# A change to a kernel

A Trainium2 kernel in Tile. Each change is traced through the code before it is run; then its result is given, and at the end why.

## The inputs

From the reference program:

~~~python
D_MODEL = 1024
BATCH = 1
SEQ = 1024
DEPTH = 1
DEC_BATCH = 8
DEC_SEQ = 1
PAST_LEN = 8192
PAGE_SIZE = 128
N_META = 16
D_MIX = D_MODEL
HG_WIDTH = D_MIX // 2
HG_HEAD_DIM = 128
HG_HEADS = HG_WIDTH // HG_HEAD_DIM
HG_CHUNK = 64
SSM_WIDTH = D_MIX - HG_WIDTH
SSM_HEAD_DIM = 64
SSM_HEADS = SSM_WIDTH // SSM_HEAD_DIM
SSM_GROUPS = 2
SSM_STATE = 128
SSM_CHUNK = 128
CONV_WIDTH = 4
CONV_DIM = SSM_WIDTH + 2 * SSM_GROUPS * SSM_STATE
D_FF = 2816
D_IN_PROJ = 4 * HG_WIDTH + SSM_WIDTH + CONV_DIM + SSM_HEADS
SPLITS = (HG_WIDTH, 2 * HG_WIDTH, 3 * HG_WIDTH, 4 * HG_WIDTH,
          4 * HG_WIDTH + SSM_WIDTH, 4 * HG_WIDTH + SSM_WIDTH + CONV_DIM)
EPS = 1e-6
kernel_name = 'hymba_hgrn2_mamba2_macaron_step'
_drawn_inputs = setup_inputs
def setup_inputs(seed: int = 0) -> dict:
    key = jax.random.key(seed)
    ks = jax.random.split(key, 32)
    f32 = jnp.float32
    def nrm(k, shape, scale):
        return scale * jax.random.normal(k, shape, f32)
    L = DEPTH
    dt0 = jnp.exp(jax.random.uniform(ks[20], (L, SSM_HEADS), f32, math.log(1e-3), math.log(1e-1)))
    return {
        'x_prompt': nrm(ks[0], (BATCH, SEQ, D_MODEL), 1.0),
        'x_sample': nrm(ks[1], (DEC_BATCH, DEC_SEQ, D_MODEL), 1.0),
        'state_hgrn': nrm(ks[2], (L, DEC_BATCH, HG_HEADS, HG_HEAD_DIM, HG_HEAD_DIM), 0.3),
        'state_ssm': nrm(ks[3], (L, DEC_BATCH, SSM_HEADS, SSM_HEAD_DIM, SSM_STATE), 0.1),
        'state_conv': nrm(ks[4], (L, DEC_BATCH, CONV_WIDTH - 1, CONV_DIM), 1.0),
        'meta_tokens': nrm(ks[5], (N_META, D_MODEL), 1.0),
        'lb_logits': nrm(ks[6], (L + 1, HG_WIDTH), 0.5),
        'norm_ffn1': 1.0 + nrm(ks[7], (L, D_MODEL), 0.02),
        'w_ffn1_gate': nrm(ks[8], (L, D_MODEL, D_FF), D_MODEL ** -0.5),
        'w_ffn1_up': nrm(ks[9], (L, D_MODEL, D_FF), D_MODEL ** -0.5),
        'w_ffn1_down': nrm(ks[10], (L, D_FF, D_MODEL), D_FF ** -0.5),
        'norm_mix': 1.0 + nrm(ks[11], (L, D_MODEL), 0.02),
        'w_in': nrm(ks[12], (L, D_MODEL, D_IN_PROJ), D_MODEL ** -0.5),
        'hg_norm': 1.0 + nrm(ks[13], (L, HG_WIDTH), 0.02),
        'conv_w': nrm(ks[14], (L, CONV_WIDTH, CONV_DIM), CONV_WIDTH ** -0.5),
        'conv_b': nrm(ks[15], (L, CONV_DIM), 0.01),
        'dt_bias': dt0 + jnp.log(-jnp.expm1(-dt0)),
        'a_log': jnp.log(jax.random.uniform(ks[21], (L, SSM_HEADS), f32, 1.0, 16.0)),
        'd_skip': 1.0 + nrm(ks[16], (L, SSM_HEADS), 0.1),
        'ssm_norm': 1.0 + nrm(ks[17], (L, SSM_WIDTH), 0.02),
        'w_out': nrm(ks[18], (L, D_MIX, D_MODEL), D_MIX ** -0.5),
        'norm_ffn2': 1.0 + nrm(ks[19], (L, D_MODEL), 0.02),
        'w_ffn2_gate': nrm(ks[22], (L, D_MODEL, D_FF), D_MODEL ** -0.5),
        'w_ffn2_up': nrm(ks[23], (L, D_MODEL, D_FF), D_MODEL ** -0.5),
        'w_ffn2_down': nrm(ks[24], (L, D_FF, D_MODEL), D_FF ** -0.5),
        'norm_final': 1.0 + nrm(ks[25], (D_MODEL,), 0.02),
    }
def setup_inputs(seed=0):
    import zlib
    import numpy as np
    out = dict(_drawn_inputs(seed))
    spreads = {}
    factors = {'norm_ffn1': 4.262,
     'hg_norm': 8.0,
     'conv_b': 4.043,
     'ssm_norm': 5.452,
     'norm_ffn2': 8.0,
     'norm_final': 2.804}
    for name, (base, spread) in spreads.items():
        noise = np.random.default_rng([zlib.crc32(name.encode()), seed]).standard_normal(out[name].shape)
        drawn = base * np.exp(spread * noise) if base else spread * noise
        out[name] = __import__('jax').numpy.asarray(drawn.astype(out[name].dtype))
    for name, factor in factors.items():
        out[name] = (out[name] * factor).astype(out[name].dtype)
    return out
~~~

## The kernel

This version passes the check below. Parts that the changes do not touch are left out, as marked.

~~~python
# ... lines 1 to 5 stand in the diff
from concourse.masks import make_identity
from concourse._compat import with_exitstack
F32 = mybir.dt.float32
F32R = mybir.dt.float32r
U8 = mybir.dt.uint8
AF = mybir.ActivationFunctionType
ALU = mybir.AluOpType
PSUM = bass.MemoryType.PSUM
DRAM = bass.MemoryType.DRAM
P = 128
D = 1024
KT = D // P
NM = 16
SEQ = 1024
TP = NM + SEQ
NS = 8
T = TP + NS
DFF = 2816
EPS = 1e-6
Q = T // 4
CHUNKS = [(0, 350), (350, 350), (700, 348)]
CW = 350
SW = 1056
NH = 4
SLOTS = {"u": 30, "s": 8}
NC = 9
CT = [(128 * c, 128) for c in range(8)] + [(1024, 16)]
LEVELS = [1, 2, 4, 8, 16, 32, 64]
C_Q, C_F, C_I, C_G, C_Z, C_X, C_DT = 0, 512, 1024, 1536, 2048, 2560, 3584
class Pack:
    def __init__(self, K, tag="s"):
        self.K = K
        self.tag = tag
        self.left = 0
    def tile(self, shape, dt=F32):
        n = 1
        for s in shape[1:]:
            n *= s
        if n > self.left:
            self.cur = self.K.slot(self.tag)
            self.left = SW
        t = self.cur[: shape[0], SW - self.left : SW - self.left + n]
        self.left -= n
        if len(shape) == 3:
            t = t.rearrange("p (a b) -> p a b", a=shape[1])
        elif len(shape) == 4:
            t = t.rearrange("p (a b c) -> p a b c", a=shape[1], b=shape[2])
        return t
class Core:
    def __init__(self, ctx, tc):
        self.nc = tc.nc
        self.tc = tc
        ent = ctx.enter_context
        self.const = ent(tc.tile_pool(name="const", bufs=1))
# ... lines 60 to 71 stand in the diff
    def slot(self, tag, w=SW, dt=F32):
        t = self.big.tile([P, SW], dt, tag=tag, name=self.uid(tag), bufs=SLOTS[tag])
        return t[:, :w]
    def t(self, w=CW):
        t = self.tmp.tile([P, 2 * Q], F32, tag="t", name=self.uid("t"), bufs=9)
        return t[:, :w]
    def raw(self, w=512):
        t = self.tmp.tile([P, 512], F32, tag="r", name=self.uid("r"), bufs=8)
        return t[:, :w]
    def psum2(self):
# ... lines 82 to 87 stand in the diff
            return t[:, 0]
        t, self.half = self.half, None
        return t[:, 1]
    def psm(self):
        return self.mis.tile([P, 512], F32, tag="mis", name=self.uid("mis"))
    def pack(self, tag="s"):
        return Pack(self, tag)
    def ws(self, dt=F32R):
        return self.wsp.tile([P, 1024], dt, tag="ws", name=self.uid("ws"))
    def weights(self, ap):
        n, c = 512 // ap.shape[-1], ap.shape[-1]
        out = []
        for part in [ap[:, b] for b in range(ap.shape[1])] if len(ap.shape) == 4 else [ap[:, k : k + n] for k in range(0, ap.shape[1], n)]:
            raw = self.raw()
            self.nc.sync.dma_start(raw.rearrange("p (k c) -> p k c", k=n), part)
            out.append(self.split_w(raw))
        return [[t[:, 512 * i + k * c : 512 * i + k * c + c] for t in out for k in range(n)] for i in range(2)]
    def split_w(self, raw, t=None):
        t = self.ws() if t is None else t
        w = raw.shape[1]
        self.split(raw, t[:, :w], t[:, 512 : 512 + w])
        return t
    def split(self, src, hi, lo):
        self.nc.scalar.copy(hi, src)
        self.nc.vector.tensor_sub(lo, src, hi.bitcast(F32))
    def mm3(self, ps, whi, wlo, xhi, xlo, first, last, more=False):
        mm = self.nc.tensor.matmul
        mm(ps, whi, xhi, start=first, stop=False, skip_group_check=more)
        mm(ps, whi, xlo, start=False, stop=False, skip_group_check=more)
        mm(ps, wlo, xhi, start=False, stop=last, skip_group_check=more)
    def rstd(self, out, ps, w, after=None):
        nc = self.nc
        if after is not None:
            with self.tc.issue_after(after.ins):
                ld = nc.scalar.preload_act_table_set("natural_log_exp_and_others")
            with self.tc.issue_after(ld.ins):
                return self.rstd(out, ps, w)
        r = self.t(w)
        q = self.t(w)
        nc.scalar.activation(q, ps, AF.Ln, bias=self.eps)
        nc.scalar.activation(r, q, AF.Exp, scale=-0.5, bias=self.lna)
        nc.vector.scalar_tensor_tensor(q, r, -1.0, r, ALU.mult, ALU.mult)
        nc.vector.scalar_tensor_tensor(q, ps, EPS, q, ALU.add, ALU.mult)
        nc.vector.scalar_tensor_tensor(out, q, 3.0 * 2.0 ** (-2.0 / 3.0), r, ALU.add, ALU.mult)
def rstd_wide(K, v, r, after):
    nc = K.nc
    with K.tc.issue_after(after.ins):
        ld = nc.scalar.preload_act_table_set("natural_log_exp_and_others")
    with K.tc.issue_after(ld.ins):
        parts = [(v[:, s : s + T // 2], r[:, s : s + T // 2]) for s in (0, T // 2)]
        for vp, rp in parts:
            nc.scalar.activation(rp, vp, AF.Ln)
        for vp, rp in parts:
            nc.scalar.activation(rp, rp, AF.Exp, scale=-0.5, bias=K.lna)
        nc.vector.tensor_mul(v, v, r)
        nc.vector.scalar_tensor_tensor(v, v, -1.0, r, ALU.mult, ALU.mult)
        nc.vector.scalar_tensor_tensor(r, v, 3.0 * 2.0 ** (-2.0 / 3.0), r, ALU.add, ALU.mult)
class Norm:
    def __init__(self, K, h, spread=None):
        self.K, self.h, self.spread = K, h, spread
        self.rt = {}
        self.sq = {}
    def r(self, q):
        if self.spread:
            return self.spread.quarter(q)
        return self.rt[q // 2][:, (q % 2) * Q : (q % 2) * Q + Q]
    def add(self, k, q):
        K = self.K
        hs = self.h[k][:, q * Q : q * Q + Q]
        if q not in self.sq:
            self.sq[q] = K.t(Q)
            self.an = K.nc.scalar.activation(self.sq[q], hs, AF.Square)
        else:
            t = K.t(Q)
            self.an = K.nc.scalar.activation(t, hs, AF.Square)
            K.nc.gpsimd.tensor_add(self.sq[q], self.sq[q], t)
    def end(self, q, table=True):
        K = self.K
        if not self.spread and q // 2 not in self.rt:
            self.rt[q // 2] = K.t(2 * Q)
        ps = K.psm()
        K.nc.tensor.matmul(ps[:, :Q], K.ones[D], self.sq[q], start=True, stop=True)
        K.rstd(self.r(q), ps[:, :Q], Q, self.an if table else None)
class Spread:
    def __init__(self, K):
        self.K = K
        self.t = None
    def tile(self):
        if self.t is None:
            self.t = self.K.slot("u", T)
        return self.t
    def quarter(self, q):
        return self.tile()[:, q * Q : q * Q + Q]
# ... lines 181 to 183 left out
    K.xhi, K.xlo = ([K.slot("u", T, F32R) for k in range(KT)] for i in range(2))
def plain_x(K, norm, wcol, q):
    cs = slice(q * Q, q * Q + Q)
    xn = {}
    def job(k):
        if k < KT:
            xn[k] = K.t(Q)
# ... lines 191 to 196 left out
class Blocks:
    def __init__(self, K, half):
        self.K, self.half = K, half
# ... lines 200 to 203 left out
    def scaled(self, h, wcol, ps):
        for p in ps:
            k0, n = {1: (0, 0), 7: (0, 1), 2: (4, 0), 3: (4, 1)}[p]
            q = 2 * self.half + n
            t = self.new(p)
            for k in range(4):
                self.K.nc.scalar.activation(t[:, k * Q : k * Q + Q], h[k0 + k][:, q * Q : q * Q + Q], AF.Identity, scale=wcol[:, k0 + k : k0 + k + 1])
# ... lines 211 to 224 left out
def proj(K, wh, wl, evac, chunks=(0, 1, 2)):
    for c in chunks:
        c0, w = CHUNKS[c]
        ps = K.psum()[:, :w]
# ... lines 229 to 235 left out
class Steps:
    def __init__(self):
        self.steps = []
        self.at = {}
    def before(self, i, fn):
        self.at.setdefault(max(i, 0), []).append(fn)
    def add(self, mm, post=None):
        self.steps.append((mm, post))
# ... lines 244 to 255 left out
        self.K, self.n = K, n
# ... lines 257 to 284 left out
def product(K, ps, w, op, n, first, last, more=False):
    for k in range(n):
        ks = slice(k * Q, k * Q + Q)
        wh, wl = (w[:, o + k * P : o + k * P + P] for o in (0, 512))
        K.mm3(ps, wh, wl, op[0][:, ks], op[1][:, ks], first and k == 0, last and k == n - 1, more)
class Unit:
    def __init__(self, K, w, ops, n, post):
        self.K, self.w, self.ops, self.n, self.post = K, w, ops, n, post
        self.ps = {}
    def bank(self, p, cs, mis):
        b = {2: 1, 3: 5, 4: 7}.get(p, p)
        if (b, cs) not in self.ps:
            K = self.K
            if len(cs) == 2:
                self.ps[b, cs] = K.psum2()[:, :, :Q]
            else:
                self.ps[b, cs] = (K.psm() if mis and b == 7 else K.psum())[:, None, :Q]
        return self.ps[b, cs]
    def step(self, S, p, c, cs, mis=False):
        def mm():
            new = p in (1, 6, 5, 7)
            b = self.bank(p, cs, mis)
            product(self.K, b[:, cs.index(c)], self.w[p], self.ops[c][p], self.n, new, True, not new)
# ... lines 308 to 314 left out
def pair(K, S, wg, wu, f, ops, spread, hid, first=None):
# ... lines 316 to 320 left out
    def temp(n, cs):
        if n not in tm:
            tm[n] = halves(K.t(2 * Q))
        return tm[n][:, cs]
    def times_r(n, i, cs, src=None):
        t = temp(n, cs)
        nc.vector.tensor_mul(t, t if src is None else src, spread.lanes(i, cs))
        return t
    def post(p, cs, b):
# ... lines 330 to 345 left out
        else:
            nc.vector.tensor_add(temp("u0", cs), b, temp("v", cs))
            times_r("u0", 0, cs)
            if "h" not in tm:
                tm["h"] = True
                hid.append(K.slot("s", T))
            for n in range(2):
                nc.vector.tensor_mul(halves(hid[0][:, n * 2 * Q : n * 2 * Q + 2 * Q])[:, cs], temp(f"g{n}", cs), temp(f"u{n}", cs))
    if not first:
        left.plan(S, s0, int(f == 1))
        Unit(K, left.w, [o.op for o in ops], 4, post).both(S)
# ... lines 357 to 369 left out
    unit = Unit(K, left.w, [o.op for o in ops], 4, post_first)
# ... lines 371 to 377 left out
class Hidden:
    def __init__(self, K):
        self.K = K
        self.d = {p: K.dram.tile([P, 2, FP, Q], F32, name=K.uid("hd")) for p in ORDER}
    def jobs(self, S, i, hid, e0, e1):
        K = self.K
        t, b = {}, {}
        def block(n):
            return hid[n // 2][0][:, n % 2 * 2 * Q : n % 2 * 2 * Q + 2 * Q]
        def val(p):
            return b[p] if p in b else block({1: 0, 12: 1, 2: 2, 3: 3}[p])
        def sub(p, x, y):
# ... lines 390 to 392 left out
            o = (p in (6, 4)) * 2 * Q
            b[p] = t[s][:, o : o + 2 * Q]
# ... lines 395 to 398 left out
        for at, args in zip((e0 + 1, *(e1 + k for k in ks)), ((5, 12, 1), (6, 3, 5), (7, 3, 12), (4, 2, 6))):
            S.before(at, lambda args=args: sub(*args))
            S.before(at + 2, lambda p=args[0]: store(p))
        for at, p in ((e0 + 2, 1), (e1 + 1, 3), (e1 + 2, 2)):
            S.before(at, lambda p=p: store(p))
    def load(self, S, p, at):
        K = self.K
        op = [{}, {}]
        def load(g, c):
            i, n = GROUPS[g]
            op[c][g] = K.slot("u", n * Q, F32R), K.slot("u", n * Q, F32R)
# ... lines 410 to 421 left out
def down(K, S, wdv, hidden, src, h, after):
# ... lines 423 to 426 left out
    def tiles(j):
        for _ in range(2):
            h.append(K.slot("s", T))
            hs.append(h[-1].rearrange("p (c n t) -> p c n t", c=2, n=2))
    def residual(o, at):
        box = []
        def load():
            box.append(K.slot("u", T))
            nc.sync.dma_start(box[0], src(o))
        S.before(at - 8, load)
        S.before(at, lambda: nc.vector.tensor_add(h[o], h[o], box[0]))
    for o in range(KT):
        residual(o, s0 + 74 + 5 * o)
    def pieces(p, j, g, b, tag):
        i0, n = GROUPS[g]
        raw = {}
        def load(a):
            i, o = {11: (0, 0), 12: (1, 0), 21: (0, 1), 22: (1, 1)}[a]
            raw[a] = K.raw(n * P)
            nc.sync.dma_start(raw[a].rearrange("p (k c) -> p k c", k=n), wdv[:, 2 * i0 + i : 2 * (i0 + n) : 2, (2 * j + o) * P : (2 * j + o) * P + P])
        def val(x):
            return raw[x] if x in raw else sums[j, g]
        def sum_(x, y, op):
            if p == 5:
                if (j % 2, g) == (0, 0):
                    sums["slots"] = [K.slot("u", 1024) for _ in range(3)]
                sums[j, g] = sums["slots"][g][:, j % 2 * 512 : j % 2 * 512 + n * P]
            nc.vector.tensor_tensor(raw[22] if p == 7 else sums[j, g], val(x), val(y), op)
        def hi():
            src = val({1: 11, 7: 22, 4: 22, 2: 12}.get(p, 0))
            w[p, j, g] = K.ws() if tag is None else K.slot(tag, 1024, F32R)
            nc.scalar.copy(w[p, j, g][:, : n * P], src)
            box.append(src)
        def lo():
            t = w[p, j, g]
            nc.vector.tensor_sub(t[:, 512 : 512 + n * P], box[0], t[:, : n * P].bitcast(F32))
        box = []
        for a in {1: (11,), 5: (21, 22), 6: (11,), 7: (22,), 3: (12,), 4: (22,), 2: (12,)}[p]:
            S.before(b - 13, lambda a=a: load(a))
        if p in (5, 6, 7, 3):
            x, y = {5: (21, 22), 6: (0, 11), 7: (22, 0), 3: (12, 0)}[p]
            S.before(b - 9, lambda: sum_(x, y, ALU.add if p == 5 else ALU.subtract))
        S.before(b - 8, hi)
        S.before(b - 7, lo)
    def matmuls(p, j, g, c, op, ps):
        product(K, ps, w[p, j, g], op[c][g], GROUPS[g][1], g == 0, g == 2)
    def post(p, j, cs, b):
        if p == 1:
            tiles(j)
            for i in range(2):
                for n in range(2):
                    nc.scalar.mul(hs[2 * j + i][:, cs, n], b, 0.5)
            return
        for i, n in {5: ((0, 1), (1, 1)), 6: ((0, 1), (1, 0), (1, 1)), 7: ((1, 0), (1, 1)), 3: ((0, 1),), 4: ((1, 0),), 2: ((0, 0),)}[p]:
            t = hs[2 * j + i][:, cs, n]
            nc.vector.scalar_tensor_tensor(t, b, 0.5, t, ALU.mult, ALU.add)
        for i, n in {3: ((0, 1), (1, 1)), 4: ((1, 0),), 2: ((0, 0),)}.get(p, ()):
            if then:
                for c in range(cs.start, cs.stop):
                    then(2 * j + i, 2 * c + n)
    for a, p in enumerate(DORDER):
        b = s0 + 24 * a
        if a == 0:
            at = [b + k for k in (-14, -11, -11, -9, -9, -7)], [b + k for k in (-8, -7, -6, -5, -4, -2)]
        else:
            at = [b - 22 + 3 * m for m in range(6)], [b - 16 + 3 * m for m in range(6)]
        op = hidden.load(S, p, at)
        if a < 6:
            for j in range(KT // 2):
                box = []
                for g in range(3):
                    pieces(p, j, g, b + 6 * j + 2 * g, None)
                    for c in range(2):
                        def mm(p=p, j=j, g=g, c=c, op=op, box=box):
                            if not box:
                                box.append(K.psum2()[:, :, :Q])
                            matmuls(p, j, g, c, op, box[0][:, c])
                        S.add(mm, (lambda p=p, j=j, box=box: post(p, j, slice(0, 2), box[0])) if (g, c) == (2, 1) else None)
        else:
            then = after(S, h, b - 48 + 24, b + 12, b + 24)
            for j in range(KT // 2):
                for g in range(3):
                    pieces(p, j, g, b + 3 * j + g, None if j < 2 else "u")
            for c in range(2):
                for j in range(KT // 2):
                    box = []
# ... lines 513 to 519 stand in the diff
    NF = DFF // P
    wgv = wg.rearrange("(k p) c -> p k c", p=P)
    wuv = wu.rearrange("(k p) c -> p k c", p=P)
    wdv = wd.rearrange("(f p) c -> p f c", p=P)
    E = mybir.EngineType
    with K.tc.manual_schedule(engines={E.PE, E.DVE, E.Activation, E.SP}):
        S = Steps()
        hidden = Hidden(K)
        for i in range(NF // 2):
            hid, e = [], []
            for f in (2 * i, 2 * i + 1):
                hid.append([])
                pair(K, S, wgv, wuv, f, ops, spread, hid[-1], first if f == 0 else None)
                e.append(len(S.steps))
            hidden.jobs(S, i, hid, *e)
        h = []
        down(K, S, wdv, hidden, src, h, after)
        S.run()
    return h
def constants(K, a):
    nc = K.nc
    cst = K.const
    K.ident = cst.tile([P, P], F32, name="ident")
    make_identity(nc, K.ident)
    K.ones = {}
    for n in (1, D):
        K.ones[n] = cst.tile([P, P], F32, name=f"ones{n}")
        nc.vector.memset(K.ones[n], 1.0 / n)
    K.eps = cst.tile([P, 1], F32, name="eps")
    nc.vector.memset(K.eps, EPS)
    K.lna = cst.tile([P, 1], F32, name="lna")
    nc.vector.memset(K.lna, -math.log(2.0) / 3.0)
def parameters(K, a):
    nc = K.nc
    rows = {"norm_mix": 8, "norm_ffn2": 8, "conv_w": 32, "conv_b": 8, "hg_norm": 4, "ssm_norm": 4, "lb_logits": 8}
    off = {}
    n = 8
    prm = K.t(2 * P)
    nc.scalar.dma_start(prm[:8, P : 2 * P], a["norm_ffn1"].rearrange("l (k p) -> (l k) p", p=P))
    for name, r in rows.items():
        off[name] = (n, r)
        nc.gpsimd.dma_start(prm[n - 8 : n - 8 + r, :P], a[name].rearrange("l (k p) -> (l k) p" if len(a[name].shape) == 2 else "l j (k p) -> (l j k) p", p=P))
        n += r
    first = K.const.tile([P, 8], F32, name="col1")
    K.col = K.const.tile([P, n - 8], F32, name="col")
    K.pc = {name: K.col[:, o - 8 : o - 8 + r] for name, (o, r) in off.items()}
    K.pc["norm_ffn1"] = first
    def columns(dst, src):
        m = src.shape[0]
        ps = K.psm()
        nc.tensor.transpose(ps[:, :m], src, K.ident[:m, :m])
        nc.vector.tensor_copy(dst, ps[:, :m])
    return lambda: columns(first, prm[:8, P : 2 * P]), lambda: columns(K.col, prm[: n - 8, :P])
def constants_mix(K, a):
    nc = K.nc
    cst = K.const
    K.st = K.pack()
    K.tri = cst.tile([P, P], F32, name="tri")
    nc.gpsimd.affine_select(K.tri, K.ones[1], pattern=[[1, P]], compare_op=ALU.is_ge, fill=0.0, base=0, channel_multiplier=-1)
    K.mid = cst.tile([P, 32], U8, name="mid")
    for r in range(0, P, 32):
        nc.gpsimd.tensor_copy(K.mid[r : r + 32], K.ident[r : r + 32, r : r + 32])
    K.mask = {}
    for m in LEVELS[:5]:
        nb = 64 // m
        f = K.sml.tile([P, 64], F32, tag="mf", name=K.uid("mf"))
        fv = f.rearrange("p (b i) -> p b i", i=m)
        on = K.ones[1][:, :64].rearrange("p (b i) -> p b i", i=m)
        nc.gpsimd.affine_select(fv, on, pattern=[[-2 * m, nb], [0, m]], compare_op=ALU.is_ge, fill=0.0, base=0, channel_multiplier=1)
        nc.gpsimd.affine_select(fv, fv, pattern=[[2 * m, nb], [0, m]], compare_op=ALU.is_ge, fill=0.0, base=m - 1, channel_multiplier=-1)
        u = cst.tile([P, 16], U8, name=f"mask{m}")
        for r in range(0, P, 32):
            nc.gpsimd.tensor_copy(u[r : r + 32], f[r : r + 32, r // 2 : r // 2 + 16])
        K.mask[m] = u
    l0, l1 = K.pc["lb_logits"][:, 0:4], K.pc["lb_logits"][:, 4:8]
    e = K.st.tile([P, 12])
    nc.vector.tensor_max(e[:, 8:12], l0, l1)
    nc.vector.tensor_sub(e[:, 0:4], l0, e[:, 8:12])
    nc.vector.tensor_sub(e[:, 4:8], l1, e[:, 8:12])
    nc.scalar.activation(e[:, 0:8], e[:, 0:8], AF.Exp)
    nc.vector.tensor_add(e[:, 8:12], e[:, 0:4], e[:, 4:8])
    nc.vector.reciprocal(e[:, 8:12], e[:, 8:12])
    K.lb = cst.tile([P, 4], F32, name="lb")
    K.oml = cst.tile([P, 4], F32, name="oml")
    nc.vector.tensor_mul(K.lb, e[:, 0:4], e[:, 8:12])
    nc.vector.tensor_scalar(K.oml, K.lb, -1.0, 1.0, ALU.mult, ALU.add)
    K.dtb = K.st.tile([P, 8])
    nc.sync.dma_start(K.dtb, a["dt_bias"].to_broadcast([P, 8]))
    K.an = K.st.tile([P, 8])
# ... lines 609 to 611 left out
    K.dcol = K.st.tile([P, 4])
    for hf in range(2):
        nc.sync.dma_start(K.dcol[64 * hf : 64 * hf + 64, :], a["d_skip"].rearrange("l (j f) -> f l j", f=2)[hf].to_broadcast([64, 4]))
    K.sel16 = cst.tile([16, 8], F32, name="sel16")
    s2 = K.sml.tile([16, 8], F32, tag="s2", name="s2", bufs=1)
# ... lines 617 to 626 left out
class Input:
    def __init__(self, K, a, wcol, ops, spread):
        self.K, self.wcol, self.ops, self.spread = K, wcol, ops, spread
# ... lines 630 to 632 left out
        self.tiles = [(2 * Q * c + t0, min(P, 2 * Q - t0)) for c in range(2) for t0 in range(0, 2 * Q, P)]
        self.st = K.sml.tile([P, 3, 10], F32, tag="st0", name="st0", bufs=1)
# ... lines 635 to 646 left out
    def place(self, i):
        K = self.K
# ... lines 649 to 655 left out
        def parts(b):
            src = ps[4 * b // m * m].rearrange("p (k t) -> p k t", t=n) if n == P else ps[0][:, : KT * n].rearrange("p (k t) -> p k t", t=n)[:, 4 * b : 4 * b + 4]
            for q in range(4):
                c0, c1 = max(t0, q * Q), min(t0 + n, q * Q + Q)
                if c0 < c1:
                    yield q, slice(c0 - q * Q, c1 - q * Q), src[:, :, c0 - t0 : c1 - t0]
# ... lines 662 to 669 left out
    def place_k(self, k):
        K = self.K
# ... lines 672 to 674 left out
        for q, c0, c1 in ((2, 0, Q), (3, Q, 4 * P)):
            K.nc.scalar.activation(self.block(k // 4, q)[:, k % 4, : c1 - c0], ps[:, c0:c1], AF.Identity, scale=self.wcol[:, k : k + 1])
            K.nc.scalar.copy(self.raw_block(k // 4, q)[:, k % 4, : c1 - c0], ps[:, c0:c1])
    def block(self, b, q):
        o = self.ops[q // 2]
# ... lines 680 to 689 left out
        self.K.nc.scalar.activation(self.x[i], self.x[i], AF.Square, accum_out=self.st[:n, 0, i : i + 1])
    def store(self, half):
        dv = self.d.rearrange("(b k p) t -> b p k t", p=P, b=2)
        for q in (2 * half, 2 * half + 1):
            for b in range(2):
                self.K.nc.sync.dma_start(dv[b][:, :, q * Q : q * Q + Q], self.raw[b, q])
    def rms(self, half):
        K = self.K
        token_rstd(K, *(self.st[:, j, 5 * half : 5 * half + 5] for j in range(3)))
        d = self.diag[half] = K.t(2 * Q)
        for i in range(5):
            c = slice(P * i, min(P * i + P, 2 * Q))
            K.nc.scalar.activation(d[:, c], K.ident[:, : c.stop - c.start], AF.Identity, scale=self.st[:, 1, 5 * half + i : 5 * half + i + 1])
    def spread_r(self, half):
        K = self.K
        for n in range(2):
            ps = K.psm()[:, :Q]
            K.nc.tensor.matmul(ps, K.ones[1], self.diag[half][:, n * Q : n * Q + Q], start=True, stop=True)
            K.nc.scalar.copy(self.spread.quarter(2 * half + n), ps)
# ... lines 709 to 721 left out
def ssm_project(K, a, o):
# ... lines 723 to 727 left out
    wd = K.sml.tile([P, KT, 16], F32R, tag="wdt", name="wdt", bufs=1)
# ... lines 729 to 731 left out
    def proj_dt(c):
        c0, w = CHUNKS[c]
        ps = K.psum()
# ... lines 735 to 745 left out
    K.xs = []
# ... lines 747 to 756 left out
    def conv(k, rt):
# ... lines 758 to 767 left out
        K.xs.append(act)
        pr = K.psm()
        nc.tensor.transpose(pr[:11, :P], rt[:, TP : TP + 11], K.ident)
        cr = K.sml.tile([16, P], F32, tag="cr", name=K.uid("cr"))
# ... lines 772 to 774 left out
    proj_first(K, [unit(k) for k in range(3)])
# ... lines 776 to 789 left out
    K.dt = small("dt")
# ... lines 791 to 813 left out
    K.da = da
# ... lines 815 to 819 left out
    K.cum = small("cum")
# ... lines 821 to 825 left out
    K.wdec = small("wdec")
# ... lines 827 to 830 left out
    K.ecl = small("ecl")
# ... lines 832 to 836 left out
    K.cumd = K.dram.tile([72, P], F32, name="cumd")
# ... lines 838 to 876 left out
        py = K.psm()
# ... lines 878 to 907 left out
    K.y = xs
# ... lines 909 to 970 left out
def ssm_gate(K, a, g):
# ... lines 972 to 974 left out
    for i in (2 * g, 2 * g + 1):
# ... lines 976 to 979 left out
        units.append((*K.weights(wv[:, :, C_Z + i * P : C_Z + (i + 1) * P]), ev))
# ... lines 981 to 1001 left out
def hgrn_project(K, a, hd, which, jobs=3):
# ... lines 1003 to 1031 left out
    def load(x):
        ahead.append(K.weights(wv[:, :, cols[x] + hd * P : cols[x] + hd * P + P]))
# ... lines 1034 to 1045 left out
def hgrn_scan(K, a, o, hd, u):
    nc = K.nc
    q, f, kg, v = u["q"], u["f"], u["k"], u["v"]
    def small(tag, r, w=P):
        return K.sml.tile([r, w], F32, tag=tag, name=K.uid(tag), bufs=1)
# ... lines 1051 to 1053 left out
    for half in range(2):
        ps = K.psm()
        for i in range(4):
            t0 = 512 * half + P * i
            nc.tensor.transpose(ps[:, i * P : (i + 1) * P], v[:, t0 : t0 + P], K.ident)
        nc.scalar.copy(vt[:, 512 * half : 512 * half + 512], ps)
# ... lines 1060 to 1064 left out
    vd = K.dram.tile([8, P], F32, name=K.uid("vd"))
# ... lines 1066 to 1072 left out
    p8 = small("p8", 16, 16)
# ... lines 1074 to 1130 left out
    for half in range(2):
        ps = K.psm()
        for i in range(4):
            t0 = 512 * half + P * i
            nc.tensor.transpose(ps[:, i * P : (i + 1) * P], kg[:, t0 : t0 + P], K.ident)
        nc.scalar.copy(kt[:, 512 * half : 512 * half + 512], ps)
# ... lines 1137 to 1158 left out
    for half in range(2):
        po = K.psm()
        for i in range(4):
            c = 4 * half + i
# ... lines 1163 to 1166 left out
        pieces.append((po, 512 * half, 512))
# ... lines 1168 to 1183 left out
    pieces.append((po8, 1024, 24))
# ... lines 1185 to 1199 left out
def out_proj(K, a, h, part, ops, half, after=None, mid=None):
    wv = a["w_out"][0].rearrange("(b s k p) c -> s p b k c", p=P, s=2, b=2)[part]
    for u in range(4):
# ... lines 1203 to 1205 left out
        for ot in (2 * u, 2 * u + 1):
            os_ = slice((ot % 2) * P, (ot % 2) * P + P)
            for q in (2 * half, 2 * half + 1):
                cs = slice(q * Q, q * Q + Q)
                ps = K.psum()[:, :Q]
                for k in range(4):
                    hi, lo = ops[k]
# ... lines 1213 to 1219 left out
class Final:
    def __init__(self, K, o, h, nf, i):
        self.K, self.o, self.h, self.nf, self.i = K, o, h, nf, i
        self.t0, self.n = P * i, min(P, T - P * i)
    def begin(self):
        K, n = self.K, self.n
        self.st = K.sml.tile([P, 4], F32, tag="ssq", name=K.uid("ssq"))
        self.yt = K.slot("u", D)
        self.ps = []
        for b in range(2):
# ... lines 1230 to 1233 left out
            self.ps.append(ps)
# ... lines 1235 to 1245 left out
class LastFinal:
    def __init__(self, K, o, h, nf, tiles):
        self.K, self.o, self.h, self.nf, self.tiles = K, o, h, nf, tiles
# ... lines 1249 to 1252 left out
    def first(self):
        K = self.K
        self.st = K.sml.tile([P, 6, 3], F32, tag="ssl", name="ssl", bufs=1)
# ... lines 1256 to 1262 left out
    def second(self):
        K, st = self.K, self.st
        two = K.psum2()
# ... lines 1266 to 1274 left out
        K, st = self.K, self.st
# ... lines 1276 to 1286 left out
def body(ctx, tc, a, o):
    nc = tc.nc
    K = Core(ctx, tc)
# ... lines 1290 to 1293 left out
    ops = [Blocks(K, i) for i in range(2)]
    spread = Spread(K)
    x = Input(K, a, wn1, ops, spread)
# ... lines 1297 to 1299 left out
    def first1(S, w):
        o, e = ops
# ... lines 1302 to 1309 left out
        for i in range(2):
            scaled, raw = x.place(i)
            for fn in (scaled, raw):
                fn(0)
                fn(1)
        w.hi(1)
        scaled, raw2 = x.place(2)
        scaled(0)
        o.cast(1)
        scaled(1)
        raw2(0)
        raw2(1)
        scaled, raw3 = x.place(3)
        scaled(0)
        o.low(1)
        scaled(1)
        w.lo(1)
        w.hi(2)
        o.cast(2)
        scaled, raw4 = x.place(4)
        scaled(0)
        scaled(1)
        raw3(0)
        raw3(1)
        o.low(2)
        o.sum_(5)
        w.lo(2)
        o.cast(5)
        w.sum_(5)
        w.hi(5)
        raw4(0)
        raw4(1)
        x.store(0)
        columns()
        o.sum_(6)
        x.square(0)
        def tail():
            scaled, raw = x.place(9)
            for fn in (scaled, raw):
                fn(0)
                fn(1)
        before(S, 1, (o.low, 5), (w.lo, 5), (o.cast, 6), (w.sum_, 6), (w.hi, 6), (o.sum_, 7), (x.square, 1))
        before(S, 2, (o.low, 6), (w.lo, 6), (o.cast, 7), (w.sum_, 7), (w.hi, 7), (w.sum_, 3), (o.sum_, 4), (x.place_k, 0), (x.place_k, 1), (x.square, 2))
        before(S, 3, (o.low, 7), (w.lo, 7), (o.cast, 3), (w.hi, 3), (x.place_k, 2), (x.place_k, 3), (x.square, 3), (x.square, 4))
        before(S, 4, (o.low, 3), (w.lo, 3), (tail,), (e.cast, 1), (e.sum_, 5), (o.cast, 4), (x.place_k, 4), (x.rms, 0), (x.place_k, 5))
        before(S, 5, (x.spread_r, 0), (o.low, 4), (e.cast, 5), (e.low, 1), (x.place_k, 6), (x.place_k, 7), (x.store, 1))
        before(S, 6, (e.cast, 2), (e.sum_, 6), (e.low, 5), (e.cast, 6), (e.low, 2), (x.square, 5), (x.square, 6))
        before(S, 7, (e.sum_, 7), (e.low, 6), (e.cast, 7), (e.sum_, 4), (x.square, 7), (x.square, 8), (x.square, 9))
        before(S, 8, (w.hi, 4), (e.low, 7), (w.lo, 4), (e.cast, 3), (x.rms, 1))
        before(S, 9, (e.cast, 4), (e.low, 3))
        before(S, 10, (x.spread_r, 1), (e.low, 4))
        return 1, 2, 5, 6, 7, 3, 4
    def from1(o):
        return x.d[o * P : (o + 1) * P, :]
    def after1(S, h, e3, e0, e1):
        nm = Norm(K, h)
        def x_mix(q):
            jobs.extend(plain_x(K, nm, wnm, q))
        jobs = []
        def some(n):
            for _ in range(n):
                if jobs:
                    jobs.pop(0)()
        def spill(half):
            cs = slice(half * 2 * Q, half * 2 * Q + 2 * Q)
            for k in range(KT):
                nc.sync.dma_start(hsp[k * P : (k + 1) * P, cs], h[k][:, cs])
        for q in (1, 3):
            S.before(e3 + q + 7, lambda q=q: nm.end(q))
        S.before(e0, lambda: new_x(K))
        S.before(e0 + 2, lambda: nm.end(0))
        S.before(e0 + 2, lambda: x_mix(0))
        S.before(e0 + 2, lambda: x_mix(1))
        S.before(e0 + 3, lambda: spill(0))
        for i in range(3, 12):
            S.before(e0 + i, lambda: some(2))
        for q in (2, 3):
            if q == 2:
                S.before(e1, lambda: nm.end(2))
            S.before(e1, lambda q=q: x_mix(q))
# ... lines 1390 to 1400 stand in the diff
    nc.sync.dma_start(o["conv_sample"][0, :, 0:2, :], a["state_conv"][0, :, 1:3, :])
    kept = []
    for hd in range(NH):
        u = hgrn_project(K, a, hd, "qfv", 4 if hd == 0 else 3)
        pieces = hgrn_scan(K, a, o, hd, u)
        if hd == 0:
            ssm_gate(K, a, 0)
            ssm_norm(K, 0, "s")()
            for i in range(2):
                spill(2 + i, K.y[i])
        u.update(hgrn_project(K, a, hd, "g"))
        hgrn_out(K, hd, pieces, u["g"], "s" if hd < 3 else "u")
        if hd < 2:
            spill(hd, u["g"])
        else:
            kept.append(u["g"])
    ssm_gate(K, a, 1)
    kept += K.y[2:]
    opa = [(K.xhi[i], K.xlo[i]) for i in range(4)]
    for c0, w in CHUNKS:
        cs = slice(c0, c0 + w)
        for i, (hi, lo) in enumerate(opa):
            t = K.t(w)
            nc.sync.dma_start(t, md[i * P : (i + 1) * P, cs])
            K.split(t, hi[:, cs], lo[:, cs])
    norm1 = ssm_norm(K, 1, "u")
    h = []
    for k in range(KT):
        t = K.slot("s", T)
        nc.sync.dma_start(t, hsp[k * P : (k + 1) * P, :])
        h.append(t)
    out_proj(K, a, h, 0, opa, 0, mid=norm1)
    opb = []
    for t in kept:
        hi, lo = K.slot("u", T, F32R), K.slot("u", T, F32R)
        K.split(t, hi, lo)
        opb.append((hi, lo))
    spread2 = Spread(K)
    nf2 = Norm(K, h, spread2)
    hd2 = [K.dram.tile([P, T], F32, name=K.uid("hd")) for k in range(KT)]
    def keep2(half):
        for k in range(KT):
            cs = slice(half * 2 * Q, half * 2 * Q + 2 * Q)
            nc.sync.dma_start(hd2[k][:, cs], h[k][:, cs])
    def after2(k, q):
        nf2.add(k, q)
        if k == KT - 1 and q < 2:
            nf2.end(q)
            if q == 1:
                keep2(0)
# ... lines 1451 to 1456 stand in the diff
        for p in (1, 7, 4, 2):
            w.load(p)
        o.scaled(h, wn2, (1, 7))
        o.cast(1)
        o.sum_(5)
        o.scaled(h, wn2, (2, 3))
        o.cast(5)
        o.low(1)
        o.cast(2)
        o.sum_(6)
        o.low(5)
        o.cast(6)
        o.low(2)
        o.sum_(7)
        o.cast(7)
        o.low(6)
        o.sum_(4)
        o.cast(3)
        o.low(7)
        o.cast(4)
        o.low(3)
        o.low(4)
        for p in (5, 6, 7, 3):
            w.sum_(p)
        w.split(1)
        w.split(5)
        e.scaled(h, wn2, (1, 7))
        e.cast(1)
        e.sum_(5)
        e.low(1)
        e.cast(5)
        w.split(2)
        e.low(5)
        w.split(6)
        e.scaled(h, wn2, (2, 3))
        w.split(7)
        w.split(3)
        before(S, 1, (e.cast, 2), (e.sum_, 6))
        before(S, 2, (e.low, 2), (e.cast, 6), (e.sum_, 7), (nf2.end, 2), (nf2.end, 3, False))
        before(S, 3, (e.low, 6), (e.cast, 7), (e.sum_, 4))
        before(S, 4, (e.low, 7), (e.cast, 3))
        before(S, 5, (e.low, 3), (e.cast, 4))
        before(S, 6, (e.low, 4), (keep2, 1))
        before(S, 8, (w.split, 4))
        return 1, 5, 2, 6, 7, 3, 4
    def after3(S, h, e3, e0, e1):
        nf = []
        def norm_w():
            nf.append(K.slot("u", D))
            nc.sync.dma_start(nf[0], a["norm_final"][None, :].to_broadcast([P, D]))
        S.before(e3, norm_w)
        for i, at in ((3, e3 + 6), (7, e3 + 11), (8, e3 + 16), (0, e0 + 1), (1, e0 + 3), (2, e0 + 5)):
            f = Final(K, o, h, nf, i)
            S.before(at, f.begin)
            S.before(at + 2, f.root)
            S.before(at + 3, f.end)
        last = LastFinal(K, o, h, nf, (4, 5, 6))
        S.before(e1 - 5, last.first)
# ... lines 1515 to 1521 stand in the diff
    "a_log", "d_skip", "ssm_norm", "w_out", "norm_ffn2", "w_ffn2_gate", "w_ffn2_up", "w_ffn2_down", "norm_final",
]
_OUTS = [
    ("y_prompt", (1, SEQ, D)),
    ("y_sample", (NS, 1, D)),
    ("hgrn_prompt", (1, 1, NH, P, P)),
    ("ssm_prompt", (1, 1, 8, 64, P)),
    ("conv_prompt", (1, 1, 3, D)),
    ("hgrn_sample", (1, NS, NH, P, P)),
    ("ssm_sample", (1, NS, 8, 64, P)),
    ("conv_sample", (1, NS, 3, D)),
]
def kernel(**inputs):
    import numpy as _np
    import concourse.bacc as _bacc
    import concourse.tile as _tile
    from concourse.bass_utils import run_bass_kernel_spmd as _run
    nc = _bacc.Bacc("TRN2", target_bir_lowering=False, num_devices=1, dynamic_dma_scratch_size=1024)
    arrays, a, o = {}, {}, {}
    for name in _INS:
        x = _np.ascontiguousarray(inputs[name])
        arrays[f"in_{name}_dram"] = x
        a[name] = nc.dram_tensor(f"in_{name}_dram", x.shape, mybir.dt.from_np(x.dtype), kind="ExternalInput").ap()
    for i, (name, shape) in enumerate(_OUTS):
        o[name] = nc.dram_tensor(f"out_{i}_dram", shape, F32, kind="ExternalOutput").ap()
    with _tile.TileContext(nc) as tc:
        body(tc, a, o)
    r = _run(nc, [arrays], core_ids=[0])
    return tuple(r.results[0][f"out_{i}_dram"] for i in range(len(_OUTS)))
~~~

## The check

Each version is built for the chip and then run in the instruction-level simulator with its race detector on. The run must end, and the outputs must be finite and agree with the reference within bounds. A version can fail by a data race, a semaphore race, a deadlock, NaN or inf, wrong values, a read of memory that it has not written, or a refusal by the build. The simulator fills memory that was never written with NaN and refuses most reads of bytes that still belong to an earlier tile. Tile gives a tile its slot at its first write; tiles of one tag take their slots in the order in which the code first writes them, while other ready work may be reordered; a deadlock over slots is found when the kernel is built.

## Change 1, to the kernel above

~~~diff
--- before.py
+++ after.py
@@ -1,5 +1,5 @@
 import math
-from contextlib import ExitStack
+from contextlib import ExitStack, contextmanager
 import concourse.bass as bass
 import concourse.tile as tile
 from concourse import mybir
@@ -60,12 +60,16 @@
         self.wsp = ent(tc.tile_pool(name="wsp", bufs=6))
         self.tmp = ent(tc.tile_pool(name="tmp", bufs=2))
         self.sml = ent(tc.tile_pool(name="sml", bufs=2))
-        self.acc = ent(tc.tile_pool(name="acc", bufs=2, space=PSUM))
         self.mis = ent(tc.tile_pool(name="mis", bufs=4, space=PSUM))
         self.dram = ent(tc.tile_pool(name="dr", bufs=1, space=DRAM))
         self.big = ent(tc.tile_pool(name="big", bufs=1))
         self.n = 0
         self.half = None
+    @contextmanager
+    def banks(self, pairs):
+        with self.tc.tile_pool(name="acc", bufs=2 if pairs else 4, space=PSUM) as self.acc:
+            self.pairs = pairs
+            yield
     def uid(self, s):
         self.n += 1
         return f"{s}_{self.n}"
@@ -82,6 +86,8 @@
         self.half = None
         return self.acc.tile([P, 2, 512], F32, tag="acc", name=self.uid("acc"))
     def psum(self):
+        if not self.pairs:
+            return self.acc.tile([P, 512], F32, tag="acc", name=self.uid("acc"))
         if self.half is None:
             t = self.psum2()
             self.half = t
@@ -513,7 +519,7 @@
                     for g in range(3):
                         def mm(p=p, j=j, g=g, c=c, op=op, box=box):
                             if not box:
-                                box.append(K.psum()[:, :Q])
+                                box.append(K.psum2()[:, 0, :Q])
                             matmuls(p, j, g, c, op, box[0])
                         S.add(mm, (lambda p=p, j=j, c=c, box=box: post(p, j, slice(c, c + 1), box[0][:, None])) if g == 2 else None)
 def ffn(K, wg, wu, wd, ops, spread, src, first, after):
@@ -1390,11 +1396,14 @@
         S.before(e1, lambda: some(99))
         S.before(e1, lambda: spill(1))
         return nm.add
-    ffn(K, a["w_ffn1_gate"][0], a["w_ffn1_up"][0], a["w_ffn1_down"][0], ops, spread, from1, first1, after1)
+    with K.banks(True):
+        ffn(K, a["w_ffn1_gate"][0], a["w_ffn1_up"][0], a["w_ffn1_down"][0], ops, spread, from1, first1, after1)
     constants_mix(K, a)
     md = K.dram.tile([D // 2, T], F32, name="mspill")
     def spill(i, t):
         nc.sync.dma_start(md[i * P : (i + 1) * P, :], t)
+    mixed = ExitStack()
+    mixed.enter_context(K.banks(False))
     ssm_project(K, a, o)
     K.jobs = ssm_samples(K, a, o)
     ssm_scan(K, a, o)
@@ -1451,6 +1460,7 @@
     out_proj(K, a, h, 1, opb, 0, after2)
     out_proj(K, a, h, 0, opa, 1)
     out_proj(K, a, h, 1, opb, 1, after2)
+    mixed.close()
     ops2 = [Blocks(K, i) for i in range(2)]
     def first2(S, w):
         o, e = ops2
@@ -1515,7 +1525,8 @@
         S.before(e1 - 2, last.second)
         S.before(e1, last.third)
         return None
-    ffn(K, a["w_ffn2_gate"][0], a["w_ffn2_up"][0], a["w_ffn2_down"][0], ops2, spread2, lambda o: hd2[o], first2, after3)
+    with K.banks(True):
+        ffn(K, a["w_ffn2_gate"][0], a["w_ffn2_up"][0], a["w_ffn2_down"][0], ops2, spread2, lambda o: hd2[o], first2, after3)
 _INS = [
     "x_prompt", "x_sample", "state_hgrn", "state_ssm", "state_conv", "meta_tokens", "lb_logits", "norm_ffn1",
     "w_ffn1_gate", "w_ffn1_up", "w_ffn1_down", "norm_mix", "w_in", "hg_norm", "conv_w", "conv_b", "dt_bias",
~~~

### Trace

1. The diff, hunk by hunk.
 - Imports: `contextmanager` is added beside `ExitStack`.
 - `Core.__init__`: the permanent pool `acc` (PSUM, `bufs=2`) is removed. A method `banks(pairs)` opens a pool `acc` with 2 or 4 buffers and sets `self.acc` and `self.pairs`.
 - `psum()`: with `pairs` false it returns a whole tile `[P, 512]` of tag `acc`.
 - `down`, last product (`a == 6`): `K.psum()[:, :Q]` becomes `K.psum2()[:, 0, :Q]`.
 - `body`: the first `ffn` runs inside `K.banks(True)`, the mixer inside an `ExitStack` holding `K.banks(False)`, closed after the last `out_proj`, and the second `ffn` inside `K.banks(True)`.

2. PSUM space. A `[P, 2, 512]` F32 tile is 4096 bytes per partition, two banks. With pairs, 2 x 2 = 4 banks and `mis` with `bufs=4` takes 4 more: 8 of 8. Without pairs, 4 x 1 + 4 = 8. The Trainium skill's PSUM page gives 8 banks of 2 KiB per partition, so both phases fill PSUM exactly. This holds only if two `acc` pools are never open together. The first `with` ends before `constants_mix`, `mixed.close()` stands before `ops2`, and the third opens at the last `ffn`: the intervals are disjoint.

3. Is the nesting of pools sound? `mis`, `dram` and `big` are entered on the body's stack before any `banks` call, and `acc` is entered after and left before them. Last opened is first closed each time. `with ... as self.acc` binds an attribute, which Python allows, and `self.pairs` is set before `yield`, so before any `psum()` in the block.

4. Does any printed caller allocate from `acc` outside a block? Before the first `ffn`, `parameters` returns closures whose `columns` uses `K.psm()`; `constants` uses no PSUM tile itself. `constants_mix` stands between the first two blocks; its printed lines use `K.sml`, `K.const` and `K.st`. `first1`, `after1`, `first2` and `after3` are passed to `ffn` and called through it. `ssm_project`, `hgrn_project`, `ssm_gate` and `out_proj` are all between `enter_context` and `mixed.close()`. The jobs in `K.jobs` belong to the mixer. Lines 609 to 611, 617 to 626 and 1290 to 1299 are left out and cannot be checked for a stray call.

5. Can `self.half` carry a tile of a closed pool into a later block? In the first `ffn`, `pair` with `first` calls `K.psum()` for single columns and may leave a half. `down` then calls `K.psum2()` for `a < 6`, and each call runs `self.half = None`. The last eight tiles are now `psum2()` too, so each clears it again. No printed `psum()` follows in `after1`: `Norm.end` takes `K.psm()`. In the mixer the early return leaves `half` alone, so it is still None when the second `ffn` starts. The stale handle cannot arise along these lines.

6. Shapes of the new returns. `K.psum()` in the mixer is now a tile rather than an AP slice. `proj` uses `K.psum()[:, :w]` with w up to 350, `out_proj` uses `K.psum()[:, :Q]` with Q = 262. Both give `[P, w]` as before. Tiles taken bare from `psm()` are already sliced and read bare, as in `nc.scalar.copy(vt[...], ps)`, so the type serves. In `down`, `K.psum2()[:, 0, :Q]` is `[P, 262]`, and `box[0][:, None]` is `[P, 1, 262]`, matching `hs[...][:, cs, n]` with a one-wide `cs`. The width 262 F32 is 1048 bytes, inside one bank.

7. Does the mixer need more slots than it has? Before, two pair tiles gave four halves, a pair freed only when both halves were read. Now four tiles are freed one by one. A caller that holds any number up to four consecutive results still fits: the window of the last four results is never smaller than the old one, which ranged from three to four at a pair boundary. A `psum2()` inside the mixer would ask for 4 x 2 banks; the printed one, in `LastFinal.second`, runs in the second `ffn`. Omitted mixer lines cannot be judged.

8. Does the last product of `down` deadlock with two slots? Tiles run c = 0, j = 0..3, then c = 1, j = 0..3, three steps each. First trip: (0,0) takes slot 0, (0,1) slot 1, (0,2) waits for slot 0, which is freed by `post(3 or 2, ...)` of (0,0), a vector instruction `scalar_tensor_tensor(t, b, 0.5, t, ...)`. That post waits only on matmuls of (0,0) and on `t`, already written by earlier products. The PE reaches (0,2) three steps after (0,0) ended. Middle trip, (1,0) reuses the slot of (0,2): same relation. Last, (1,3) reuses that of (1,1). The vector queue would have to hold work needing a later matmul ahead of that post. `Steps.run` is omitted, but products `a < 6` use the same two slots and post pattern.

9. The neighbour in the second `ffn`: `LastFinal.second` takes `two = K.psum2()` at `e1 - 2`. With `e1 = b + 24`, tile (1,3) covers steps e1-3 to e1-1, so it has its slot already; `two` takes that of (1,2), whose last step is e1-4. Its post does not depend on `two`. No tile of `down` follows to wait for `two`. `Final.begin` has hidden allocations on lines 1230 to 1233; a pair there would be drained by its own root and end.

10. Unused half and flags. The second bank of the pair in step 8 is never written and never read: all uses go through index 0, so NaN cannot come from it. Every group begins with `g == 0` and `k == 0` as `start`, which clears the written bits of its own bank as the Trainium skill's PSUM page says. In `Unit`, the accumulating products remain in banks from `psum2` or `psum` halves, as they were.

11. Reuse of banks between pools. When a mixer tile lands on a bank of the former pair pool, what orders it after the last reader? Tile tracks accesses and creates a release per tile dependent on all accessors, and its allocator gives disjoint ranges to overlapping lifetimes. The readers of the first phase are all written before the `with` ends, and those of the mixer before `mixed.close()`: `after2` and `nf2.add` read `h` in SBUF. The ordering is Tile's, with no hand-made semaphore involved.

12. Weighing. No printed line yields a fault. The riskiest new access is the mixer's first write into banks of the closed pair pool; it is closed by the block structure around `ffn` and Tile's releases. Next is the two-slot use in `down`, closed by `post` reading only its own tile and older `h`. The remaining doubt lies in omitted allocations. The forecast is that the version will pass.

Verdict before the run: it passes the check (chance of passing: 82 in 100).

### Result

The version passed the check.

## Why change 1 passed

A near version deadlocked:

~~~text
DeadlockException: Deadlock detected!
Tile p8_1465_11670 (needed by I-11671, InstMemset from kernel.py::1073) is waiting for a slot of tag 'p8' of pool 'sml' (bufs=1); all of that tag's slots are held by p8_1363_10674.
Tile acc_78_379 (needed by I-380, InstMatmult from kernel.py::114) is waiting for a slot of tag 'acc' of pool 'acc' (bufs=2); all of that tag's slots are held by acc_53_262, acc_70_335.
If the tiles on a line above must be live at the same time, raise bufs= for their tag or give some of them another tag.
  line 1551, in kernel: with _tile.TileContext(nc) as tc:
~~~

From that version to this one:

~~~diff
--- before.py
+++ after.py
@@ -65,4 +65,5 @@
         self.big = ent(tc.tile_pool(name="big", bufs=1))
         self.n = 0
+        self.half = None
     @contextmanager
     def banks(self, pairs):
@@ -83,9 +84,15 @@
         return t[:, :w]
     def psum2(self):
+        self.half = None
         return self.acc.tile([P, 2, 512], F32, tag="acc", name=self.uid("acc"))
     def psum(self):
-        if self.pairs:
-            return self.psum2()[:, 0]
-        return self.acc.tile([P, 512], F32, tag="acc", name=self.uid("acc"))
+        if not self.pairs:
+            return self.acc.tile([P, 512], F32, tag="acc", name=self.uid("acc"))
+        if self.half is None:
+            t = self.psum2()
+            self.half = t
+            return t[:, 0]
+        t, self.half = self.half, None
+        return t[:, 1]
     def psm(self):
         return self.mis.tile([P, 512], F32, tag="mis", name=self.uid("mis"))
@@ -513,5 +520,5 @@
                         def mm(p=p, j=j, g=g, c=c, op=op, box=box):
                             if not box:
-                                box.append(K.psum()[:, :Q])
+                                box.append(K.psum2()[:, 0, :Q])
                             matmuls(p, j, g, c, op, box[0])
                         S.add(mm, (lambda p=p, j=j, c=c, box=box: post(p, j, slice(c, c + 1), box[0][:, None])) if g == 2 else None)
~~~

The easiest place to break is likely the first `pair` of an `ffn`, where `Unit.bank` takes single columns: `(K.psm() if mis and b == 7 else K.psum())[:, None, :Q]`. Such tiles are long-lived. The map `{2: 1, 3: 5, 4: 7}` keeps bank 5 open from product 5 to product 3, and `first1` returns the order `1, 2, 5, 6, 7, 3, 4`, so product 6 takes a tile of its own in between.

With `bufs=2`, this version packs two single-column results into one two-bank tile: `self.half = t` and then `return t[:, 1]`. Two slots thus serve up to four results. The pairs path of `psum()` is the old code; the change only adds the branch for `not self.pairs`.

The near version returned `self.psum2()[:, 0]` each time, so every single column spent a whole slot. The message, raised for a matmult of `mm3`, shows it: `acc_78_379` waits while `acc_53_262` and `acc_70_335` hold both slots. The rule is the message's own: tiles live together need enough buffers. That these belong to the first `pair` is likely, from their low numbers; the message does not name the product. The waiting `p8` tile is likely a consequence further on. Tile found the cycle at build, so no program existed.

On a chip. No chip run of this version is shown, and a pass in the simulator leaves that open.

The trace in hindsight. The forecast held, but no step counted the live single-column tiles of the first `pair`, which the near version suggests is the tight spot. Step 10's remark that those products stay in `psum2` tiles or `psum` halves "as they were" closes it without numbers, and leaves out `psm()`, which `Unit.bank` uses for bank 7 when `mis` is set.

Step 7 is false at "the printed one, in `LastFinal.second`": four direct calls of `psum2()` outside `psum()` are printed, one in `Unit.bank`, two in `down` and one in `LastFinal.second`. All run inside an `ffn`, so its conclusion stands. Step 4 names lines 1290 to 1299 as left out, but 1294 to 1296 are printed; they show no call of `psum()`.

The pass settles, for the simulator, the doubts on omitted allocations in steps 4, 7 and 9, on `Steps.run` in step 8 and on pool reopening in step 11, which rested on left-out lines or Tile's behaviour.

To carry over. When a PSUM allocator is split into modes, count for each caller how many results are live together and how many slots each result spends; handing out only one half of a two-bank tile can exhaust its pool, and where the pools together fill PSUM exactly no bank is left for more buffers.
